# A change to a kernel

A Trainium2 kernel in raw Bass. Each change is traced through the code before it is run; then its result is given, and at the end why.

## The inputs

From the reference program:

~~~python
D_MODEL = 1024
BATCH = 1
SEQ = 256
DEPTH = 1
MEM_LEN = 256
HEAD_DIM = 64
N_HEADS = D_MODEL // HEAD_DIM
N_KV_GROUPS = 4
HEADS_PER_GROUP = N_HEADS // N_KV_GROUPS
CMP_BLOCK = 32
CMP_STRIDE = 16
SEL_BLOCK = 64
SEL_TOP_N = 16
WINDOW = 512
Q_BLOCK = 128
SEL_Q_CHUNK = 16
CONV_CH = D_MODEL
CONV_WIDTH = 31
X_HEADS = 4
X_HEAD_DIM = D_MODEL // X_HEADS
D_FF = int(math.ceil(8 * D_MODEL / 3 / 256)) * 256
REL_BUCKETS = 32
REL_MAX_DIST = 128
EPS = 1e-6
SPLIT_SIZES = (
    2 * CONV_CH,
    N_HEADS * HEAD_DIM,
    N_KV_GROUPS * HEAD_DIM,
    N_KV_GROUPS * HEAD_DIM,
    N_KV_GROUPS * HEAD_DIM,
    N_KV_GROUPS * HEAD_DIM,
    N_KV_GROUPS * HEAD_DIM,
    N_KV_GROUPS * HEAD_DIM,
    3 * N_HEADS,
    D_MODEL,
    D_MODEL,
)
N_IN = sum(SPLIT_SIZES)
SPLIT_POINTS = tuple(int(v) for v in np.cumsum(SPLIT_SIZES)[:-1])
D_MIX = D_MODEL
D_A = D_MIX // 2
D_B = D_MIX - D_A
A_GROUPS = 8
A_GROUP_DIM = D_A // A_GROUPS
CHUNK = 128
B_HEADS = 8
N_KEYS = 128
def setup_inputs(seed=0):
    out = dict(first_inputs(seed))
    for name, value in second_inputs(seed + 1).items():
        if name != "x":
            out[name + "_2"] = value
    return out
def setup_inputs(seed=0):
    import zlib
    import numpy as np
    out = dict(_drawn_inputs(seed))
    spreads = {}
    factors = {'norm_mix_g': 3.104,
     'conv_ln_g': 2.726,
     'norm_x_g': 6.649,
     'ln_v_g_2': 10.55,
     'ln_v_b_2': 9.861,
     'b_spatial_2': 10.412,
     'out_norm_a_g_2': 10.774,
     'out_norm_b_g_2': 10.305,
     'norm2_g_2': 9.936,
     'final_norm_g_2': 8.178,
     'conv_dw_b': 3.234,
     'conv_ln_b': 4.726,
     'norm_ffn_g': 4.305}
    for name, (base, spread) in spreads.items():
        noise = np.random.default_rng([zlib.crc32(name.encode()), seed]).standard_normal(out[name].shape)
        drawn = base * np.exp(spread * noise) if base else spread * noise
        out[name] = __import__('jax').numpy.asarray(drawn.astype(out[name].dtype))
    for name, factor in factors.items():
        out[name] = (out[name] * factor).astype(out[name].dtype)
    return out
~~~

## The kernel

This version passes the check below. Parts that the changes do not touch are left out, as marked.

~~~python
from contextlib import ExitStack
import math
import numpy as np
import concourse.bass as bass
from concourse import mybir
F32 = mybir.dt.float32
F32R = mybir.dt.float32r
U32 = mybir.dt.uint32
ALU = mybir.AluOpType
ACT = mybir.ActivationFunctionType
AX = mybir.AxisListType.X
P = 128
S = 256
TT = S // P
SHIFTS = 16
D = 1024
KC = D // P
RING = 4
# ... lines 19 to 21 left out
G, R, HD = 4, 4, 64
# ... lines 23 to 25 left out
NCMP = (S - CMP_BLOCK) // CMP_STRIDE + 1
XH, XHD = 4, 256
# ... lines 28 to 42 left out
(G_MIX, G_X, G_FFN, G_FINAL, G_NORM1, G_NORM2, CONV_B, CONV_LNG, CONV_LNB, G_OUT2, G_BOTH) = range(11)
def build(nc, stream, xT_d, memT_d, cols_d, dw_d, onehot_d, relb_d, pos_d, w1_d, w2_d, ident_d, iota_d,
          lnv_d, rope_d, wsT_d, bs_d, lc_d, skT_d, fg_d, out_d):
    ctx = ExitStack()
    with ctx:
        def sb(name, shape, dt=F32):
            return ctx.enter_context(nc.sbuf_tensor(name, shape, dt))
        def sem(name):
            return ctx.enter_context(nc.semaphore(name))
        raw = sb("ring_raw", [P, RING, D])
        w_hi = sb("ring_hi", [P, RING, D], F32R)
        w_lo = sb("ring_lo", [P, RING, D], F32R)
        a_hi = sb("operand_hi", [P, KC, S], F32R)
        a_lo = sb("operand_lo", [P, KC, S], F32R)
        h_hi = sb("hidden_hi", [P, 2, S], F32R)
        h_lo = sb("hidden_lo", [P, 2, S], F32R)
        arena = sb("arena", [P, P * S])
        ident = sb("ident", [P, P])
        ones = sb("ones_mean", [P, P])
        cols = sb("gain_columns", [P, 11, KC])
# ... lines 63 to 67 left out
        mx = sb("row_max", [P, 2, 6])
        sums = sb("row_sum", [P, 2, 6])
        rinv = sb("row_scale", [P, 2, 6])
# ... lines 71 to 80 left out
        xT = at(0, KC, S)
# ... lines 82 to 84 left out
        qT = at(8192, KC, S)
# ... lines 86 to 93 left out
        vx = at(25600, TT, D)
# ... lines 95 to 110 left out
        xprob = at(29936, 2, 512)
        xpT = at(4096, 2, 512)
# ... lines 113 to 149 left out
        bank = [ctx.enter_context(nc.psum_tensor(f"bank{b}", [P, 512], F32)) for b in range(8)]
# ... lines 151 to 154 left out
        unit_done = sem("unit_done")
        bank_free = [sem(f"bank_free{b}") for b in range(8)]
# ... lines 157 to 169 left out
        opnd_hi = sem("opnd_hi")
        opnd_ready = sem("opnd_ready")
# ... lines 172 to 191 left out
        conv_act = sem("conv_act")
        y_ready = sem("y_ready")
        xs = sem("xs")
        xs_max = sem("xs_max")
        xs_rinv = sem("xs_rinv")
# ... lines 197 to 202 stand in the diff
        stat_std = sem("stat_std")
        ln2 = sem("ln2")
        mixed = sem("mixed")
        roped = sem("roped")
        qk_t = sem("qk_t")
# ... lines 208 to 224 left out
        fin_copy = sem("fin_copy")
        fin_out = sem("fin_out")
        fg_in = sem("fg_in")
        stored = sem("stored")
        U = FIRST
# ... lines 230 to 235 stand in the diff
        uses, filled, base = [0] * 8, {}, {}
        def emptied(eng, name):
            b, n = filled[name]
            eng.wait_ge(bank_free[b], n)
        block = ctx.enter_context(nc.Block())
        @block.sync
        def _(sp):
# ... lines 243 to 260 left out
        def _(pe):
            def take(b, name=None):
                if uses[b]:
                    pe.wait_ge(bank_free[b], uses[b])
                uses[b] += 1
                if name is not None:
                    filled[name] = (b, uses[b])
            def drained(*banks):
                for b in banks:
                    pe.wait_ge(bank_free[b], uses[b])
            def unit(u):
                pe.wait_ge(lo_ready, u + 1)
            def three(out, wh, wl, xh, xl, start, stop, **kw):
                pe.matmul(out, wh, xh, start=start, stop=False, **kw)
                pe.matmul(out, wh, xl, start=False, stop=False, **kw)
                return pe.matmul(out, wl, xh, start=False, stop=stop, **kw)
            def chunk_ready(k, c):
                pe.wait_ge(opnd_ready, READY[k] - KC + c + 1)
            def project_cols(u, b, name=None, first=None):
                s = u % RING
                unit(u)
                take(b, name)
                for c in range(KC):
                    c0 = slice(c * P, (c + 1) * P)
                    if first is not None:
                        chunk_ready(first, c)
                    m = three(bank[b][:, 0:S], w_hi[:, s, c0], w_lo[:, s, c0], a_hi[:, c, :], a_lo[:, c, :],
                              c == 0, c == KC - 1)
                m.then_inc(unit_done, 1)
            def project_rows(u0, b, name, first=None):
                for t in range(TT):
                    take(b + t, (name, t))
                for j in range(4):
# ... lines 294 to 306 left out
                    m.then_inc(unit_done, 1)
            def operand(k):
                if k in FROM_PSUM:
                    drained(4, 5, 6, 7)
                else:
                    pe.wait_ge(opnd_ready, READY[k])
            def norm(k, b=3):
                take(b, ("norm", k))
                for c in range(KC):
                    pe.wait_ge(norm_sq, SQUARED[k] + c + 1 if k else 1)
                    m = pe.matmul(bank[b][:, 0:S], ones[:], sq[:, c, :], start=c == 0, stop=c == KC - 1)
                m.then_inc(norm_sum, 1)
# ... lines 319 to 326 left out
            cj = 0
# ... lines 328 to 350 left out
            drained(0)
            take(2, "kcmp")
            pe.matmul(bank[2][:, 0:G * NCMP], w2[0:HD, 0, :], cmid[0:HD, 0, :], start=True, stop=True).then_inc(cmp_o, 1)
            drained(1)
# ... lines 355 to 359 left out
            drained(*range(8))
# ... lines 361 to 385 left out
            def nsa_values(hh):
# ... lines 387 to 397 left out
                pe.matmul(o[r, 0:S], vcmp[0:NCMP, gp, r], pcT[0:NCMP, s, :], start=False, stop=True,
                          skip_group_check=True).then_inc(attended, 1)
# ... lines 400 to 411 left out
            m.then_inc(unit_done, 1)
# ... lines 413 to 415 left out
            drained(4, 5)
            for hh in range(NH):
# ... lines 418 to 422 left out
                project_cols(U["gattn"] + hh, 5, ("gate", hh))
            pe.wait_ge(taps, KC * CONV_W)
            take(0, "cmean")
# ... lines 426 to 429 left out
            take(1, "cvar")
            for c in range(KC):
                m = pe.matmul(bank[1][:, 0:S], ones[:], hf[:, c, :], start=c == 0, stop=c == KC - 1)
            m.then_inc(conv_var, 1)
            for k, name in ((O_CONV, "pw"), (O_Y, "wout")):
                operand(k)
                for n in range(8):
# ... lines 437 to 480 stand in the diff
                    pe.wait_ge(bank_free[b], free)
                for c in range(KC):
                    c0 = slice(c * P, (c + 1) * P)
                    if first is not None:
                        chunk_ready(first, c)
                    m = three(bank[b][:, 0:S], w_hi[:, slot, c0], w_lo[:, slot, c0], a_hi[:, c, :], a_lo[:, c, :],
                              c == 0, c == KC - 1)
                m.then_inc(unit_done, 1)
            def ffn_down(u, slot, f, par, first=False, last=False):
                pe.wait_ge(lo_ready, u + 1)
                pe.wait_ge(hid_ready, f + 1)
                for c in range(KC):
                    c0 = slice(c * P, (c + 1) * P)
                    m = three(bank[c // 2][:, (c % 2) * S:(c % 2 + 1) * S], w_hi[:, slot, c0], w_lo[:, slot, c0],
                              h_hi[:, par, :], h_lo[:, par, :], first and c % 2 == 0, last, skip_group_check=True)
                m.then_inc(unit_done, 1)
# ... lines 497 to 500 left out
                        had = uses[b + n] + (1 if (k + 1) % 2 == 0 else 0) + k // 2
                        ffn_up(i * 12 + (u0 + 2 + 3 * k + n), (u0 + 2 + 3 * k + n) % RING, b + n, i * 2 + had)
                    ffn_down(i * 12 + (u0 + 4 + 3 * k), (u0 + 4 + 3 * k) % RING, i * 4 + k, k % 2, first and k == 0)
            u0 = U["ffn"]
# ... lines 505 to 510 stand in the diff
            with pe.Fori(1, 5) as i:
                ffn_four(i)
            f = FC - 1
            u = u0 + 2 + 3 * (f - 1)
# ... lines 515 to 521 left out
            for n, name in enumerate(("ua", "va", "q2", "k2", "v2")):
                project_rows(U[name], 2 * (n % 2), name, O_2 if n == 0 else None)
                if n == 0:
                    norm(N_2, 7)
            pe.wait_ge(ln2, TT)
            pe.wait_ge(const2_in, 96)
            for t in range(TT):
                take(4 + t, ("mixed", t))
# ... lines 530 to 543 left out
            drained(0, 1, 6, 7)
# ... lines 545 to 552 left out
            for h in range(H2):
# ... lines 554 to 563 left out
                drained(2 + s)
# ... lines 565 to 606 left out
            def expert_up(u, slot, b, free, first=None):
                pe.wait_ge(lo_ready, u + 1)
                pe.wait_ge(bank_free[b], free)
                for c in range(KC):
                    c0 = slice(c * P, (c + 1) * P)
# ... lines 612 to 615 left out
                m.then_inc(unit_done, 1)
# ... lines 617 to 747 left out
        def _(act):
# ... lines 749 to 754 left out
            def hi_to(n):
                for u in range(rounded[0], min(n, UNITS)):
                    hi(u, u % RING)
                rounded[0] = max(rounded[0], n)
            def after(ins):
                ins.then_inc(act_seq, 1)
                seq[0] += 1
                act.wait_ge(act_seq, seq[0])
# ... lines 763 to 765 left out
            def copy_cols(name, n, dst, scale=1.0, func=ACT.Copy):
                from_unit(U[name] + n)
                b, _ = filled[(name, n)]
                act.activation(dst, bank[b][:, 0:S], func, scale=scale).then_inc(bank_free[b], 1)
            def copy_rows(name, first, dst, scale=1.0, func=ACT.Copy):
                from_unit(first + 3)
                for t in range(TT):
                    b, _ = filled[(name, t)]
                    act.activation(dst[t], bank[b][:, :], func, scale=scale).then_inc(bank_free[b], 1)
            def norm(k, b=3):
                act.wait_ge(norm_sum, k + 1)
                act.activation(std[:], bank[b][:, 0:S], ACT.Sqrt, bias=eps[:, 0:1]).then_inc(bank_free[b], 1)
            def squares(c):
                act.activation(sq[:, c, :], xT[:, c, :], ACT.Square).then_inc(norm_sq, 1)
            def residual_squares(name):
                for j in range(KC):
                    hi_to(U[name] + j + RING)
                    emptied(act, (name, j))
                    squares(j)
            def scaled_operand(k, gain):
                operand(k, lambda c: xT[:, c, :], lambda c: None, scale=lambda c: cols[:, gain, c:c + 1])
            def operand(k, source, ready, first=0, scale=None):
                hi_to(FIRST_USE[k] + RING - 1)
                act.wait_ge(unit_done, FIRST_USE[k]) if FIRST_USE[k] else None
                for c in range(KC):
                    ready(c)
                    act.activation(a_hi[:, c, :], source(c), ACT.Copy, scale=1.0 if scale is None else scale(c))\
                       .then_inc(opnd_hi, 1)
            def normed_operand(k, n):
                operand(k, lambda c: hf[:, c, :], lambda c: act.wait_ge(norm_out, KC * n + c + 1))
# ... lines 796 to 798 left out
            operand(O_MEM, lambda c: hf[:, c, :], lambda c: act.wait_ge(mem_in, 16))
            act.wait_ge(x_in, 16)
            act.activation(sq, xT, ACT.Square).then_inc(norm_sq, 1)
# ... lines 802 to 804 left out
            act.activation(brow[0:NH, 0:S], bank[2][0:NH, 0:S], ACT.Copy).then_inc(bank_free[2], 1)
# ... lines 806 to 814 left out
            for j in range(KC):
# ... lines 816 to 818 left out
                b, _ = filled[("uconv", 2 * j + 1)]
# ... lines 820 to 831 left out
            for odd in range(2):
                r = slice(odd * HD, (odd + 1) * HD)
                k4 = bank[2][r, 0:G * NCMP].rearrange("p (a o n) -> p a o n", a=2, o=2)[:, :, odd, :]
                ins = act.activation(kcmp[r, :].rearrange("p (a n) -> p a n", a=2), k4, ACT.Copy)
            ins.then_inc(bank_free[2], 1)
# ... lines 837 to 839 left out
            def nsa_exp(hh):
                s = hh % 2
                act.wait_ge(biased, hh + 1)
                for b in range(3):
                    for t in range(TT):
# ... lines 845 to 847 left out
                        ins = act.activation(v, v, ACT.Exp, bias=mx[:, s, k:k + 1], accum_out=sums[:, s, k:k + 1])
                ins.then_inc(exped, 1)
            from_unit(U["gates"])
            for t in range(TT):
                b, _ = filled[("gates", t)]
# ... lines 853 to 858 left out
            def gate_copy(n):
                act.wait_ge(unit_done, U["gattn"] + n + 1)
                dst = gatt[:, n, :] if n < KC else gcon[:, n - KC, :]
                act.activation(dst, bank[5][:, 0:S], ACT.Copy).then_inc(bank_free[5], 1)
            for hh in range(NH):
# ... lines 864 to 867 left out
                act.activation(pT[:, s, 0, :], bank[2][:, 0:384], ACT.Copy).then_inc(bank_free[2], 1)
                act.activation(pT[:, s, 1, :], bank[3][:, 0:384], ACT.Copy).then_inc(bank_free[3], 1)
                act.activation(pcT[0:NCMP, s, :], bank[6 + s][0:NCMP, 0:S], ACT.Copy).then_inc(bank_free[6 + s], 1)
# ... lines 871 to 876 left out
            emptied(act, ("gate", NH - 1))
# ... lines 878 to 881 left out
            for c in range(KC):
                act.wait_ge(conv_ln, c + 1)
                act.activation(sq[:, c, :], hf[:, c, :], ACT.Silu, bias=cols[:, CONV_LNB, c:c + 1]).then_inc(conv_act, 1)
            operand(O_CONV, lambda c: sq[:, c, :], lambda c: act.wait_ge(conv_act, c + 1))
            hi_to(U["wout"] + RING - 1)
            operand(O_Y, lambda c: hf[:, c, :], lambda c: act.wait_ge(y_ready, c + 1))
            residual_squares("wout")
            scaled_operand(O_X, G_X)
            norm(N_X)
            def x_exp(h):
                s = h % 2
                act.wait_ge(xs_max, h + 1)
# ... lines 894 to 921 stand in the diff
                act.activation(act2[:, par, :], act2[:, par, :], ACT.Silu).then_inc(silu_done, 1)
            def ffn_hi(par, f):
                act.wait_ge(ffn_prod, f + 1)
# ... lines 925 to 930 stand in the diff
            with act.Fori(0, 5) as i:
                for k in range(4):
                    u, par = u0 + 2 + 3 * k, (k + 1) % 2
                    hi(i * 12 + (u + 3), (u + 3) % RING)
# ... lines 935 to 941 left out
            hi_to(u + RING)
            ffn_silu(1, n0[2] + 1 + f // 2)
            hi_to(u + 1 + RING)
            ffn_hi(1, f)
            hi_to(U["ua"] + RING - 1)
            for b in range(4):
                emptied(act, ("ffn", b))
                for c in (2 * b, 2 * b + 1):
                    squares(c)
# ... lines 951 to 958 left out
            def copy_scaled(name, dst, col, func=ACT.Copy):
                from_unit(U[name] + 3)
                for t in range(TT):
                    b, _ = filled[(name, t)]
                    act.activation(dst[:, t, :], bank[b][:, :], func, scale=col[:, t:t + 1]).then_inc(bank_free[b], 1)
# ... lines 964 to 969 left out
            for n in range(2):
                for half in range(2):
                    act.wait_ge(qk_t, 2 * n + half + 1)
                    act.activation(qk2T[:, n, 2 * half:2 * half + 2, :].rearrange("p a b -> p (a b)"), bank[6 + half][:, :],
                                   ACT.Copy).then_inc(bank_free[6 + half], 1)
            def exp2(h):
                s = h % 2
                act.wait_ge(s2_biased, h + 1)
                for t in range(TT):
                    v = prob2[:, s, t * S:(t + 1) * S]
                    ins = act.activation(v, v, ACT.Exp, bias=mx[:, s, t:t + 1], accum_out=sums[:, s, t:t + 1])
                ins.then_inc(s2_exp, 1)
            exp2(0)
            for h in range(H2):
# ... lines 984 to 989 left out
                act.activation(pT2[:, s, :], bank[2 + s][:, :], ACT.Copy).then_inc(bank_free[2 + s], 1)
            row_std(stat[:, 4:8], TT + 1)
            for c in range(KC):
                act.wait_ge(mix_t, c + 1)
                b, _ = filled[("mixT", c)]
                act.activation(a_hi[:, c, :], bank[b][:, 0:S], ACT.Copy, scale=cols[:, G_OUT2, c:c + 1]).then_inc(opnd_hi, 1)
# ... lines 996 to 1001 left out
            def subkey_copy(hp):
                act.wait_ge(sk_s, hp + 1)
                b, _ = filled[("sk", hp)]
# ... lines 1005 to 1013 left out
            def early_gelu(i, k):
                u = u0 + k
                hi(i * RING + (u + 3), (u + 3) % RING)
                act.wait_ge(unit_done, i * RING + (u + 1))
# ... lines 1018 to 1023 left out
            for t in range(TT):
                act.activation(pick[:, 2, t, :], pick[:, 2, t, :], ACT.Exp, scale=rcol[:, t:t + 1]).then_inc(c_exp, 1)
# ... lines 1026 to 1034 left out
            def late_gelu(i, k):
                u = u0 + k
                hi(i * RING + (u + 3), (u + 3) % RING)
                act.wait_ge(unit_done, i * RING + (u + 1))
# ... lines 1039 to 1076 left out
        def _(dve):
            split_done, seq = [0], [0]
            def lo(u, slot):
                dve.wait_ge(hi_ready, u + 1)
                dve.tensor_tensor(w_lo[:, slot, :], raw[:, slot, :], w_hi[:, slot, :].bitcast(F32), ALU.subtract)\
                   .then_inc(lo_ready, 1)
            def lo_to(n):
                for u in range(split_done[0], min(n, UNITS)):
                    lo(u, u % RING)
                split_done[0] = max(split_done[0], n)
            def after(ins):
                ins.then_inc(dve_seq, 1)
                seq[0] += 1
                dve.wait_ge(dve_seq, seq[0])
# ... lines 1091 to 1093 left out
            def rstd(b_name):
                emptied(dve, b_name)
                after(dve.reciprocal(std[:], std[:]))
# ... lines 1097 to 1101 left out
            def scaled_rest(k, gain):
                lo_to(FIRST_USE[k] + RING - 1)
                for c in range(KC):
                    dve.wait_ge(opnd_hi, KC * k + c + 1)
                    dve.scalar_tensor_tensor(a_lo[:, c, :], xT[:, c, :], cols[:, gain, c:c + 1], a_hi[:, c, :].bitcast(F32),
                                             ALU.mult, ALU.subtract).then_inc(opnd_ready, 1)
# ... lines 1108 to 1114 left out
            def residual(name):
                for j in range(KC):
                    from_unit(U[name] + j)
                    b, _ = filled[(name, j)]
                    dve.tensor_tensor(xT[:, j, :], bank[b][:, 0:S], xT[:, j, :], ALU.add).then_inc(bank_free[b], 1)
                for j in range(KC):
                    emptied(dve, (name, j))
# ... lines 1122 to 1133 left out
            def glu(j):
                dve.wait_ge(unit_done, U["uconv"] + 2 * j + 2)
                emptied(dve, ("uconv", 2 * j + 1))
                b, _ = filled[("uconv", 2 * j)]
# ... lines 1138 to 1140 left out
            def tap(n):
# ... lines 1142 to 1144 left out
                if k == 0:
                    ins = dve.tensor_scalar(cacc[:, c, :], v, w, cols[:, CONV_B, c:c + 1], ALU.mult, ALU.add)
                else:
                    dve.wait_ge(taps, n - 1)
                    ins = dve.scalar_tensor_tensor(cacc[:, c, :], v, w, cacc[:, c, :], ALU.mult, ALU.add)
                ins.then_inc(taps, 1)
# ... lines 1151 to 1162 left out
            def nsa_bias(hh):
# ... lines 1164 to 1167 left out
                for b in range(2):
                    for t in range(TT):
                        n0, n1 = ((0, P), (P, 384))[t]
                        ins = dve.tensor_tensor_reduce(prob[:, s, 384 * b + n0:384 * b + n1], bank[b][:, n0:n1],
                                                       bias[:, hh, P:S] if t == 0 else bias[:, hh, 0:S], 1.0, MAX_FLOOR,
                                                       ALU.add, ALU.max, mx[:, s, 2 * b + t:2 * b + t + 1])
                    ins.then_inc(bank_free[b], 1)
                for t in range(TT):
                    j0 = CMP_BLOCK - 1 + P * (1 - t)
                    ins = dve.tensor_tensor_reduce(prob[:, s, 768 + t * NCMP:768 + (t + 1) * NCMP],
# ... lines 1178 to 1183 left out
                dve.tensor_scalar(mx[:, s, :], mx[:, s, :], -1.0, None, ALU.mult).then_inc(biased, 1)
            def nsa_scale(hh):
# ... lines 1186 to 1190 left out
                dve.tensor_tensor(r3, r3, gates[:, :, hh, :], ALU.mult).then_inc(scale_ready, 1)
            def nsa_out(c):
                dve.wait_ge(attended, 2 * c + 2)
                b, _ = filled[("o", c)]
                dve.tensor_copy(qT[:, c, :], bank[b][:, 0:S]).then_inc(bank_free[b], 1)
# ... lines 1196 to 1227 left out
            emptied(dve, "cmean")
            dve.tensor_tensor(hf, cacc, cacc, ALU.mult).then_inc(conv_cent, 1)
            dve.wait_ge(conv_var, 1)
            rstd("cvar")
            for c in range(KC):
                dve.scalar_tensor_tensor(hf[:, c, :], cacc[:, c, :], cols[:, CONV_LNG, c:c + 1], std[:], ALU.mult, ALU.mult)\
                   .then_inc(conv_ln, 1)
            dve.wait_ge(gate_sig, 2)
            dve.tensor_tensor(qT, qT, gatt, ALU.mult)
            operand_rest(O_CONV, lambda c: sq[:, c, :])
            for j in range(KC):
                from_unit(U["pw"] + j) if j < KC - 1 else (lo_to(U["wout"] + RING - 1), dve.wait_ge(unit_done, U["wout"]))
                b, _ = filled[("pw", j)]
                dve.tensor_tensor(cacc[:, j, :], bank[b][:, 0:S], gcon[:, j, :], ALU.mult).then_inc(bank_free[b], 1)
                emptied(dve, ("pw", j))
                if j == 0:
                    dve.wait_ge(conv_act, KC)
                dve.tensor_tensor(hf[:, j, :], cacc[:, j, :], qT[:, j, :], ALU.add).then_inc(y_ready, 1)
            operand_rest(O_Y, lambda c: hf[:, c, :])
# ... lines 1247 to 1253 stand in the diff
                   .then_inc(bank_free[b], 1)
# ... lines 1255 to 1281 stand in the diff
                dve.tensor_tensor(act2[:, par, :], bank[4 + 2 * par][:, 0:S], std[:], ALU.mult)\
                   .then_inc(bank_free[4 + 2 * par], 1)
            def ffn_gate(u, par, f, n):
                dve.wait_ge(unit_done, u + 2)
                dve.tensor_tensor(gate[:, par, :], bank[5 + 2 * par][:, 0:S], std[:], ALU.mult)\
                   .then_inc(bank_free[5 + 2 * par], 1)
                dve.wait_ge(silu_done, f + 1)
                dve.wait_ge(bank_free[5 + 2 * par], n)
                dve.tensor_tensor(act2[:, par, :], gate[:, par, :], act2[:, par, :], ALU.mult).then_inc(ffn_prod, 1)
            def hidden_rest(par, hi_sem, ready, n):
# ... lines 1292 to 1299 stand in the diff
            with dve.Fori(0, 5) as i:
                for k in range(4):
                    u, par = u0 + 2 + 3 * k, (k + 1) % 2
                    lo(i * 12 + (u + 3), (u + 3) % RING)
                    ffn_pre(i * 12 + u, par)
                    lo(i * 12 + (u + 4), (u + 4) % RING)
                    ffn_gate(i * 12 + u, par, i * 4 + (k + 1), i * 2 + (n0[1 + 2 * par] + 1 + (k + 1) // 2))
                    hidden_rest(par, hid_hi, hid_ready, i * 4 + (k + 2))
                    lo(i * 12 + (u + 5), (u + 5) % RING)
# ... lines 1309 to 1311 left out
            lo_to(u + RING)
            ffn_pre(u, 1)
            ffn_gate(u, 1, f, n0[3] + 1 + f // 2)
            lo_to(u + 1 + RING)
            hidden_rest(1, hid_hi, hid_ready, FC)
            lo_to(U["ua"] + RING - 1)
            dve.wait_ge(unit_done, U["ua"])
            for b in range(4):
                v = xT[:, 2 * b:2 * b + 2, :].rearrange("p a b -> p (a b)")
                dve.tensor_tensor(v, v, bank[b][:, :], ALU.add).then_inc(bank_free[b], 1)
# ... lines 1322 to 1327 left out
            b, _ = filled[("cols", N_2)]
            dve.tensor_tensor(pcol, bank[6][:, 1:2 * TT:2], pcol, ALU.add).then_inc(bank_free[b], 1)
# ... lines 1330 to 1332 left out
            dve.reciprocal(pcol, pcol).then_inc(col_std, 1)
            dve.wait_ge(col_std, 3)
            dve.tensor_scalar(pcolq, pcol, HD2 ** -0.5, None, ALU.mult).then_inc(col_std, 1)
            lo_to(U["ua"] + RING)
            rstd(("norm", N_2))
            for c in range(KC):
                dve.wait_ge(opnd_ready, READY[O_2] - KC + c + 1)
                dve.scalar_tensor_tensor(xT[:, c, :], xT[:, c, :], cols[:, G_FINAL, c:c + 1], std[:], ALU.mult, ALU.mult)
            lo_to(U["va"] + RING)
            dve.wait_ge(unit_done, U["va"] + 1)
# ... lines 1343 to 1353 left out
            for t in range(TT):
# ... lines 1355 to 1357 left out
                dve.tensor_tensor(va[:, t, :], va[:, t, :], lnv[:, 1, :], ALU.add).then_inc(ln2, 1)
                lo_to(U["q2"] + RING + 1 + t)
            for n, (name, rows) in enumerate((("q2", q2), ("k2", k2))):
                for j in range(4):
                    lo_to(U[name] + j + RING)
                for t in range(TT):
                    emptied(dve, (name, t))
                    x3 = rows[:, t, :].rearrange("p (a b) -> p a b", b=32)
                    xh = rows[:, t, :].rearrange("p (h a b) -> p h a b", a=2, b=32)
                    ca = tmpA[:, t, :].rearrange("p (h a b) -> p h a b", a=2, b=32)
                    sa = tmpB[:, t, :].rearrange("p (h a b) -> p h a b", a=2, b=32)
                    for k, dst in enumerate((tmpA, tmpB)):
                        ins = dve.tensor_tensor(dst[:, t, :].rearrange("p (a b) -> p a b", b=32), x3,
# ... lines 1371 to 1373 left out
                    ins = dve.tensor_tensor(xh[:, :, 1, :], ca[:, :, 1, :], sa[:, :, 0, :], ALU.add)
                    if t == 0:
                        after(ins)
                ins.then_inc(roped, 1)
# ... lines 1378 to 1380 left out
            for t in range(TT):
                emptied(dve, ("ua", t))
                dve.wait_ge(mixed, t + 1)
                for g in range(8):
                    g0 = slice(g * 64, (g + 1) * 64)
                    ins = dve.scalar_tensor_tensor(mix[:, 0, t, g0], bank[4 + t][:, g0], bs[:, g:g + 1], ua[:, t, g0],
                                                   ALU.add, ALU.mult)
                ins.then_inc(bank_free[4 + t], 1)
            def bias2(h):
# ... lines 1390 to 1393 left out
                for t in range(TT):
                    ins = dve.tensor_tensor_reduce(prob2[:, s, t * S:(t + 1) * S], bank[s][:, t * S:(t + 1) * S], lc[:, t, :],
                                                   1.0, -3e38, ALU.add, ALU.max, mx[:, s, t:t + 1])
                ins.then_inc(bank_free[s], 1)
                emptied(dve, ("s2", h))
                dve.tensor_scalar(mx[:, s, 0:TT], mx[:, s, 0:TT], -1.0, None, ALU.mult).then_inc(s2_biased, 1)
            bias2(0)
            for h in range(H2):
# ... lines 1402 to 1407 left out
                for t in range(TT):
                    ins = dve.tensor_scalar(mix[:, 1, t, h * HD2:(h + 1) * HD2], bank[4 + s][:, t * HD2:(t + 1) * HD2],
                                            rinv[:, s, t:t + 1], None, ALU.mult)
                ins.then_inc(bank_free[4 + s], 1)
# ... lines 1412 to 1426 left out
            for c in range(KC):
                dve.wait_ge(opnd_hi, KC * O_MIX2 + c + 1)
                b, _ = filled[("mixT", c)]
# ... lines 1430 to 1498 left out
            def weighted(n, token, half, q):
# ... lines 1500 to 1502 left out
                dve.tensor_tensor(v, w, v, ALU.mult).then_inc(bank_free[6 + q], 1)
# ... lines 1504 to 1521 left out
            def hidden_lo(n, par):
                dve.wait_ge(ehid_hi, n + 1)
                dve.tensor_tensor(h_lo[:, par, :], wall[:, bass.ds(n, 1), :].rearrange("p a t -> p (a t)"),
                                  h_hi[:, par, :].bitcast(F32), ALU.subtract).then_inc(ehid_ready, 1)
# ... lines 1526 to 1551 left out
            dve.wait_ge(unit_done, UNITS)
# ... lines 1553 to 1562 left out
            for t in range(TT):
                dve.scalar_tensor_tensor(fin[:, t, :], fin[:, t, :], sums[:, 0, t:t + 1], fg, ALU.mult, ALU.mult).then_inc(fin_out, 1)
def c_units(w):
    k, n = w.shape
    return w.reshape(KC, P, n // P, P).transpose(2, 1, 0, 3).reshape(n // P, P, D)
# ... lines 1568 to 1576 left out
def kernel(**inputs):
# ... lines 1578 to 1581 left out
    feats = np.concatenate([np.arange(h * HD, (h + 1) * HD) for h in heads])
    w = a["w_in"][0]
    cut = np.cumsum([2 * D, NH * HD] + [G * HD] * 6 + [3 * NH, D, D])
    wu, wq, wkc, wvc, wks, wvs, wkw, wvw, wg, wgc, wga = np.split(w, cut[:-1], axis=1)
    glu = np.stack([wu[:, :D].reshape(D, KC, P), wu[:, D:].reshape(D, KC, P)], axis=2).reshape(D, 2 * D)
    wg = wg.reshape(D, 3, NH)[:, [1, 2, 0]][:, :, heads].reshape(D, 3 * NH)
    gates = np.concatenate([wg, np.zeros((D, P - 3 * NH), np.float32)], axis=1)
    xkv, fin, fout = a["xkv_w"][0], a["ffn_in_w"][0], a["ffn_out_w"][0]
    F = FC * P
    fa, fb, fd = c_units(fin[:, :F]), c_units(fin[:, F:]), fout.reshape(FC, P, D)
    ffn = [fa[0], fb[0]]
    for f in range(1, FC):
        ffn += [fa[f], fb[f], fd[f - 1]]
    ffn.append(fd[FC - 1])
    w2i = a["w_in_2"][0]
    eu = a["expert_u_2"][0].reshape(NEXP, P, KC, P).transpose(0, 3, 2, 1).reshape(NEXP, P, D)
    ev = a["expert_v_2"][0].reshape(NEXP, P, D)
    stream = np.concatenate([
# ... lines 1600 to 1606 stand in the diff
        a["norm_mix_g"][0], a["norm_x_g"][0], a["norm_ffn_g"][0], a["final_norm_g"], a["norm1_g_2"][0], a["norm2_g_2"][0],
        a["conv_dw_b"][0], a["conv_ln_g"][0], a["conv_ln_b"][0],
        np.concatenate([a["out_norm_a_g_2"][0], a["out_norm_b_g_2"][0]]))], axis=1)
    onehot = np.zeros((32, 512), np.float32)
    m = np.arange(S)
# ... lines 1612 to 1614 left out
    lc = np.where(seen > 0, np.log(np.maximum(seen, 1)), NEG).astype(np.float32).reshape(TT, P, S).transpose(1, 0, 2)
    inv = (1.0 / (np.float32(10000.0) ** (np.arange(0, HD2, 2, dtype=np.float32) / np.float32(HD2)))).astype(np.float32)
    ang = np.arange(S, dtype=np.float32)[:, None] * inv[None, :]
    rope = np.stack([np.cos(ang), np.sin(ang)], axis=1).astype(np.float32).reshape(TT, P, 2, 32).transpose(1, 0, 2, 3)
    host = {
        "stream": stream, "xT": chunks(a["x"][0].T), "memT": chunks(a["mem"][0].T), "cols": cols,
        "dw": chunks(a["conv_dw_w"][0].T), "onehot": onehot, "relb": a["rel_bias"][:, heads],
        "pos": a["cmp_pos"][0].transpose(0, 2, 1), "w1": a["cmp_w1"][0].reshape(2, CMP_BLOCK // 2, P, HD).transpose(0, 2, 1, 3).reshape(2, P, -1), "w2": a["cmp_w2"][0],
        "ident": np.eye(P, dtype=np.float32), "iota": np.tile(np.arange(P, dtype=np.float32), (P, 1)),
# ... lines 1624 to 1636 left out
~~~

## The check

Each version is built for the chip and then run in the instruction-level simulator with its race detector on. The run must end, and the outputs must be finite and agree with the reference within bounds. A version can fail by a data race, a semaphore race, a deadlock, NaN or inf, wrong values, a read of memory that it has not written, or a refusal by the build. The simulator fills memory that was never written with NaN and refuses most reads of bytes that still belong to an earlier tile.

## Change 1, to the kernel above

~~~diff
--- before.py
+++ after.py
@@ -197,6 +197,8 @@
         xs_scaled = sem("xs_scaled")
         xpt = sem("xpt")
         xo_done = sem("xo_done")
+        xo_ready = sem("xo_ready")
+        xo_bank = sem("xo_bank")
         hid_hi = sem("hid_hi")
         hid_ready = sem("hid_ready")
         stat_ready = sem("stat_ready")
@@ -230,6 +232,7 @@
         (O_MEM, O_MIX, O_CONV, O_Y, O_X, O_XO, O_FFN, O_2, O_MIX2, O_PEER, O_EXP) = range(11)
         FIRST_USE = [U[n] for n in ("xk", "kc", "pw", "wout", "xq", "xo", "ffn", "ua", "wout2", "wq2", "expert_u")]
         FROM_PSUM = (O_XO, O_MIX2)
+        XO_IN = (2, 4, 5, 4)
         READY = [KC * (k + 1 - sum(f < k for f in FROM_PSUM)) for k in range(11)]
         (N_MIX, N_X, N_FFN, N_2, N_PEER) = range(5)
         SQUARED = [1 + KC * (k - 1) for k in range(6)]
@@ -437,44 +440,78 @@
                     project_cols(U[name] + n, 4 + cj % 4, (name, n))
                     cj += 1
             norm(N_X)
-            for n in range(8):
-                project_cols(U["xq"] + n, 4 + cj % 4, ("xq", n), O_X if n == 0 else None)
-                cj += 1
+            def x_query(n):
+                project_cols(U["xq"] + n, 4 + n % 2, ("xq", n), O_X if n == 0 else None)
             def x_scores(h):
-                take(h % 2, ("xs", h))
+                for k in range(2):
+                    emptied(pe, ("xq", 2 * h + k))
+                take(6, ("xs", h))
                 for t in range(TT):
                     for k in range(2):
-                        m = pe.matmul(bank[h % 2][:, t * S:(t + 1) * S], qT[:, 2 * h + k, t * P:(t + 1) * P],
+                        m = pe.matmul(bank[6][:, t * S:(t + 1) * S], qT[:, 2 * h + k, t * P:(t + 1) * P],
                                       kx[:, 2 * h + k, :], start=k == 0, stop=k == 1)
                 m.then_inc(xs, 1)
-            drained(4, 5, 6, 7)
-            x_scores(0)
-            for h in range(XH):
-                if h + 1 < XH:
-                    x_scores(h + 1)
-                s = h % 2
+            def x_transposes(h):
                 pe.wait_ge(xs_scaled, h + 1)
-                take(2 + s, ("xpt", h))
+                take(7, ("xpt", h))
                 for kt in range(2):
                     for t in range(TT):
-                        m = pe.transpose(bank[2 + s][:, kt * S + t * P:kt * S + (t + 1) * P],
-                                         xprob[:, s, t * S + kt * P:t * S + (kt + 1) * P], ident[:])
+                        m = pe.transpose(bank[7][:, kt * S + t * P:kt * S + (t + 1) * P],
+                                         xprob[:, h % 2, t * S + kt * P:t * S + (kt + 1) * P], ident[:])
                 m.then_inc(xpt, 1)
-                drained(2 + s)
+            def x_values(h):
+                b = XO_IN[h]
+                emptied(pe, ("xpt", h))
+                drained(b)
+                if h == 3:
+                    pe.wait_ge(xo_ready, 4)
                 for k in range(2):
-                    b = 4 + cj % 4
-                    cj += 1
-                    take(b, ("xo_in", 2 * h + k))
                     d0 = h * XHD + k * P
                     for kt in range(2):
-                        m = pe.matmul(bank[b][:, 0:S], vx[:, kt, d0:d0 + P], xpT[:, s, kt * S:(kt + 1) * S],
+                        m = pe.matmul(bank[b][:, k * S:(k + 1) * S], vx[:, kt, d0:d0 + P], xpT[:, h % 2, kt * S:(kt + 1) * S],
                                       start=kt == 0, stop=kt == 1)
                     m.then_inc(xo_done, 1)
-            operand(O_XO)
-            for n in range(8):
-                project_cols(U["xo"] + n, 4 + cj % 4, ("xo", n))
-                cj += 1
-            norm(N_FFN)
+            def x_out(n):
+                u = U["xo"] + n
+                unit(u)
+                pe.wait_ge(xo_ready, max(n + 1, 2))
+                if n == 0:
+                    for b in range(4):
+                        take(b, ("xo", b))
+                xh, xl = (h_hi, h_lo) if n < 2 else (a_hi, a_lo)
+                for c in range(KC):
+                    c0 = slice(c * P, (c + 1) * P)
+                    m = three(bank[c // 2][:, (c % 2) * S:(c % 2 + 1) * S], w_hi[:, u % RING, c0], w_lo[:, u % RING, c0],
+                              xh[:, n, :], xl[:, n, :], n == 0 and c % 2 == 0, n == KC - 1, skip_group_check=True)
+                    if n == KC - 1 and c in (1, 3, 5):
+                        m.then_inc(xo_bank, 1)
+                m.then_inc(unit_done, 1)
+            x_query(0)
+            x_query(1)
+            x_query(2)
+            x_scores(0)
+            x_query(3)
+            x_query(4)
+            x_transposes(0)
+            x_scores(1)
+            x_query(5)
+            x_values(0)
+            x_query(6)
+            x_transposes(1)
+            x_scores(2)
+            x_query(7)
+            x_values(1)
+            x_out(0)
+            x_transposes(2)
+            x_scores(3)
+            x_out(1)
+            x_values(2)
+            x_out(2)
+            x_transposes(3)
+            x_out(3)
+            x_values(3)
+            for n in range(4, 8):
+                x_out(n)
             def ffn_up(u, slot, b, free, first=None):
                 pe.wait_ge(lo_ready, u + 1)
                 if free is not None:
@@ -505,6 +542,7 @@
             base["ffn"] = uses[4:8]
             ffn_up(u0, u0 % RING, 4, uses[4], O_FFN)
             ffn_up(u0 + 1, (u0 + 1) % RING, 5, uses[5])
+            norm(N_FFN)
             for b in range(4):
                 take(b, ("ffn", b))
             ffn_four(0, True)
@@ -894,28 +932,52 @@
                 if h >= 2:
                     act.wait_ge(xpt, h - 1)
                 for t in range(TT):
-                    ins = act.activation(xprob[:, s, t * S:(t + 1) * S], bank[s][:, t * S:(t + 1) * S], ACT.Exp,
+                    ins = act.activation(xprob[:, s, t * S:(t + 1) * S], bank[6][:, t * S:(t + 1) * S], ACT.Exp,
                                          bias=mx[:, s, t:t + 1], accum_out=sums[:, s, t:t + 1])
-                ins.then_inc(bank_free[s], 1)
-            hi_to(U["xo"] + RING - 1)
-            x_exp(0)
-            for h in range(XH):
-                s = h % 2
-                if h + 1 < XH:
-                    x_exp(h + 1)
+                ins.then_inc(bank_free[6], 1)
+            def x_copy(h):
                 act.wait_ge(xpt, h + 1)
                 if h >= 2:
                     act.wait_ge(xo_done, 2 * (h - 1))
-                act.activation(xpT[:, s, :], bank[2 + s][:, :], ACT.Copy).then_inc(bank_free[2 + s], 1)
+                act.activation(xpT[:, h % 2, :], bank[7][:, :], ACT.Copy).then_inc(bank_free[7], 1)
+            def x_hi(h):
                 for k in range(2):
                     c = 2 * h + k
                     act.wait_ge(xo_done, c + 1)
-                    b, _ = filled[("xo_in", c)]
-                    act.activation(a_hi[:, c, :], bank[b][:, 0:S], ACT.Copy).then_inc(opnd_hi, 1)
-            residual_squares("xo")
-            scaled_operand(O_FFN, G_FFN)
-            emptied(act, ("xq", 7))
-            norm(N_FFN)
+                    dst = h_hi if h == 0 else a_hi
+                    act.activation(dst[:, c, :], bank[XO_IN[h]][:, k * S:(k + 1) * S], ACT.Copy).then_inc(opnd_hi, 1)
+            q0, o0 = U["xq"] + RING + 1, U["xo"] + RING + 1
+            hi_to(q0 + 2)
+            x_exp(0)
+            hi_to(q0 + 4)
+            x_copy(0)
+            x_exp(1)
+            hi_to(q0 + 5)
+            x_hi(0)
+            hi_to(q0 + 6)
+            x_copy(1)
+            x_exp(2)
+            hi_to(q0 + 7)
+            act.wait_ge(unit_done, U["xo"])
+            x_hi(1)
+            hi_to(o0)
+            x_copy(2)
+            x_exp(3)
+            hi_to(o0 + 1)
+            x_hi(2)
+            hi_to(o0 + 2)
+            x_copy(3)
+            hi_to(o0 + 3)
+            x_hi(3)
+            hi_to(U["ffn"] + RING - 1)
+            act.wait_ge(unit_done, U["ffn"] - 1)
+            for c in range(KC):
+                emptied(act, ("xo", c // 2))
+                if c == KC - 1:
+                    act.wait_ge(unit_done, U["ffn"])
+                act.activation(a_hi[:, c, :], xT[:, c, :], ACT.Copy, scale=cols[:, G_FFN, c:c + 1]).then_inc(opnd_hi, 1)
+            for c in range(KC):
+                squares(c)
             u0 = U["ffn"]
             def ffn_silu(par, n):
                 act.wait_ge(bank_free[4 + 2 * par], n)
@@ -925,6 +987,8 @@
                 act.activation(h_hi[:, par, :], act2[:, par, :], ACT.Copy).then_inc(hid_hi, 1)
             n0 = base["ffn"]
             hi(u0 + RING - 1, (u0 + RING - 1) % RING)
+            emptied(act, ("xq", 7))
+            norm(N_FFN)
             ffn_silu(0, n0[0] + 1)
             hi(u0 + RING, (u0 + RING) % RING)
             ffn_hi(0, 0)
@@ -1247,7 +1311,7 @@
             residual("wout")
             scaled_rest(O_X, G_X)
             rstd(("norm", N_X))
-            for j in range(8):
+            def x_evict(j):
                 from_unit(U["xq"] + j)
                 b, _ = filled[("xq", j)]
                 dve.scalar_tensor_tensor(qT[:, j, :], bank[b][:, 0:S], XHD ** -0.5, std[:], ALU.mult, ALU.mult)\
@@ -1255,27 +1319,70 @@
             def x_max(h):
                 s = h % 2
                 dve.wait_ge(xs, h + 1)
-                after(dve.tensor_reduce(mx[:, s, 0:TT], bank[s][:, :].rearrange("p (a b) -> p a b", a=TT), AX, ALU.max))
+                after(dve.tensor_reduce(mx[:, s, 0:TT], bank[6][:, :].rearrange("p (a b) -> p a b", a=TT), AX, ALU.max))
                 dve.tensor_scalar(mx[:, s, 0:TT], mx[:, s, 0:TT], -1.0, None, ALU.mult).then_inc(xs_max, 1)
-            lo_to(U["xo"] + RING - 1)
-            x_max(0)
-            for h in range(XH):
-                s = h % 2
-                if h + 1 < XH:
-                    x_max(h + 1)
+            def x_inverse(h):
                 emptied(dve, ("xs", h))
                 if h >= 2:
                     dve.wait_ge(xs_scaled, h - 1)
-                dve.reciprocal(rinv[:, s, 0:TT], sums[:, s, 0:TT]).then_inc(xs_rinv, 1)
+                dve.reciprocal(rinv[:, h % 2, 0:TT], sums[:, h % 2, 0:TT]).then_inc(xs_rinv, 1)
+            def x_lo(h):
                 for k in range(2):
                     c = 2 * h + k
                     dve.wait_ge(opnd_hi, KC * O_XO + c + 1)
-                    b, _ = filled[("xo_in", c)]
-                    dve.tensor_tensor(a_lo[:, c, :], bank[b][:, 0:S], a_hi[:, c, :].bitcast(F32), ALU.subtract)\
-                       .then_inc(bank_free[b], 1)
-            residual("xo")
-            scaled_rest(O_FFN, G_FFN)
-            rstd(("norm", N_FFN))
+                    xh, xl = (h_hi, h_lo) if h == 0 else (a_hi, a_lo)
+                    dve.tensor_tensor(xl[:, c, :], bank[XO_IN[h]][:, k * S:(k + 1) * S], xh[:, c, :].bitcast(F32), ALU.subtract)\
+                       .then_inc(xo_ready, 1)
+            for j in range(3):
+                x_evict(j)
+            x_max(0)
+            lo_to(U["xq"] + 3 + RING)
+            x_inverse(0)
+            x_evict(3)
+            x_evict(4)
+            x_max(1)
+            lo_to(U["xq"] + 5 + RING)
+            x_inverse(1)
+            x_evict(5)
+            lo_to(U["xq"] + 6 + RING)
+            x_lo(0)
+            x_evict(6)
+            x_max(2)
+            lo_to(U["xq"] + 7 + RING)
+            x_inverse(2)
+            x_evict(7)
+            lo_to(U["xo"] + RING)
+            x_lo(1)
+            x_max(3)
+            lo_to(U["xo"] + 1 + RING)
+            x_inverse(3)
+            lo_to(U["xo"] + 2 + RING)
+            x_lo(2)
+            lo_to(U["xo"] + 3 + RING)
+            lo_to(U["xo"] + 4 + RING)
+            x_lo(3)
+            lo_to(U["ffn"] + RING - 1)
+            def x_residual(b):
+                if b < 3:
+                    dve.wait_ge(xo_bank, b + 1)
+                else:
+                    dve.wait_ge(unit_done, U["ffn"])
+                v = xT[:, 2 * b:2 * b + 2, :].rearrange("p a b -> p (a b)")
+                dve.tensor_tensor(v, v, bank[b][:, :], ALU.add).then_inc(bank_free[b], 1)
+            def x_rest(b):
+                emptied(dve, ("xo", b))
+                for c in (2 * b, 2 * b + 1):
+                    dve.wait_ge(opnd_hi, KC * O_FFN + c + 1)
+                    dve.scalar_tensor_tensor(a_lo[:, c, :], xT[:, c, :], cols[:, G_FFN, c:c + 1], a_hi[:, c, :].bitcast(F32),
+                                             ALU.mult, ALU.subtract).then_inc(opnd_ready, 1)
+            x_residual(0)
+            x_residual(1)
+            x_rest(0)
+            x_residual(2)
+            x_rest(1)
+            x_residual(3)
+            x_rest(2)
+            x_rest(3)
             u0, n0 = U["ffn"], base["ffn"]
             def ffn_pre(u, par):
                 dve.wait_ge(unit_done, u + 1)
@@ -1292,8 +1399,9 @@
                 dve.wait_ge(hi_sem, n)
                 dve.tensor_tensor(h_lo[:, par, :], act2[:, par, :], h_hi[:, par, :].bitcast(F32), ALU.subtract)\
                    .then_inc(ready, 1)
+            lo(u0 + RING - 1, (u0 + RING - 1) % RING)
+            rstd(("norm", N_FFN))
             ffn_pre(u0, 0)
-            lo(u0 + RING - 1, (u0 + RING - 1) % RING)
             ffn_gate(u0, 0, 0, n0[1] + 1)
             lo(u0 + RING, (u0 + RING) % RING)
             hidden_rest(0, hid_hi, hid_ready, 1)
@@ -1600,7 +1708,7 @@
         c_units(xkv[:, :D]), r_units(xkv[:, D:D + 512]), r_units(xkv[:, D + 512:]), c_units(wkc), c_units(wvc),
         c_units(glu), c_units(wq[:, feats]), c_units(wks), c_units(wkw), c_units(gates),
         r_units(np.concatenate([wvs, wvw], axis=1)), c_units(wga[:, feats]), c_units(wgc[:, feats]),
-        c_units(a["conv_pw_w"][0][:, feats]), c_units(a["w_out"][0][feats]), c_units(a["xq_w"][0]), c_units(a["xo_w"][0]),
+        c_units(a["conv_pw_w"][0][:, feats]), c_units(a["w_out"][0][feats]), c_units(a["xq_w"][0]), a["xo_w"][0].reshape(KC, P, D),
         np.stack(ffn)] + [r_units(w2i[:, 512 * n:512 * (n + 1)]) for n in range(5)] + [
         c_units(a["w_out_2"][0]), c_units(a["w_query_2"][0]), eu, ev])
     cols = np.stack([chunks(v)[:, :, 0] for v in (
~~~

### Trace

1. Hunks in order.
- Semaphores `xo_ready`, `xo_bank`; table `XO_IN = (2, 4, 5, 4)`.
- PE: xq goes to banks 4/5, scores to bank 6, transposes to bank 7. The values of head h fill both halves of one bank, `XO_IN[h]`. xo becomes accumulation over input chunks into banks 0-3. The order is interleaved, and `norm(N_FFN)` moves after two `ffn_up` calls.
- ACT: `x_exp` on bank 6, `x_copy` on bank 7, `x_hi` into `h_hi` (h=0) or `a_hi`; new FFN operand loop; norm moved.
- DVE: `x_evict`, `x_lo`, `x_residual`, `x_rest`; `rstd` moved.
- Host: `xo_w` as row chunks `reshape(KC, P, D)`.

2. xo arithmetic. Unit n is the 128 input rows of chunk n, all 1024 outputs. `x_out(n)` takes columns `c0` as the stationary operand and `xh[:, n, :]` as the moving one, so output chunk c gains chunk n's part. The layout agrees with `fd`, which `ffn_down` uses identically. Chunks 0 and 1 come from `h_hi`, shape [P, 2, S], so indices 0 and 1 fit; chunks 2-7 come from `a_hi`.

3. Does the start flag lose a half? `n == 0 and c % 2 == 0` clears the bank once, at the even c. The odd c finds clear bits and overwrites, then n=1..7 accumulate. In `x_values`, the start at k=1 clears bits in a bank whose k=0 group has already ended; the Trainium skill's PSUM page says data survive that clear. The numbers hold.

4. Uncounted use of `XO_IN` banks.
- Bank 2: `x_out(0)` retakes it after `pe.wait_ge(xo_ready, max(n + 1, 2))`, which is 2, so both `x_lo(0)` reads are over.
- Bank 4 for h=1: `drained(4)` covers `x_evict(6)`. For h=3, `pe.wait_ge(xo_ready, 4)` covers `x_lo(1)`.
- Bank 5: `drained(5)` covers `x_evict(7)`. `ffn_up` on banks 4 and 5 follows `x_out(7)`, which waited for 8.
Reuse from one head to the next is ordered.

5. Deadlock, with RING = 4 and each `hi` taken as gated by the unit four earlier (its body is left out).
- First trips: xq0 to xq2 need bank 4 emptied once, by `x_evict(0)`. `hi_to(q0 + 2)` reaches xq6, needing xq2, which PE finishes without ACT's later work. `x_scores(0)` needs evicts 0 and 1, both before `x_max(0)`.
- Middle: `hi_to(q0 + 4)` needs xq3 and xq4, whose banks come free with evicts 1 and 2. `x_max(1)` needs `x_scores(1)`, after transposes 0, after `x_inverse(0)` and the scaling, whose code is left out. `x_hi(0)` needs `x_values(0)`, after `x_copy(0)`. `hi_to(q0 + 7)` needs xq7, whose bank comes from evict 5.
- Last: `hi_to(o0 + 3)` needs xo3, which needs `xo_ready` 4 from `x_lo(1)`. `x_values(3)` needs `x_copy(3)`. `x_out(7)` needs 8 from `x_lo(3)`. No cycle appears.

6. Semaphore counts. `xo_ready` rises only on DVE, `xo_bank` only on PE. ACT still gives 8 `opnd_hi` for O_XO, so `KC * O_FFN + c + 1` = 49..56 is met by the right copies. O_XO was already in `FROM_PSUM`, so leaving `opnd_ready` alone matches READY. N_FFN expects `norm_sq` from 9 upward, and the squares supply 10 to 17. SQUARED[2] + c + 1 = 10..17, which agrees.

7. SBUF reuse. `x_hi(1)` writes `a_hi[2]` after `act.wait_ge(unit_done, U["xo"])`, so every xq read is done. `xpT` slot 0 for h=2 waits `xo_done` 2; slot 1 for h=3 waits 4. `rinv` slot reuse waits `xs_scaled`. The FFN copies wait `unit_done` `U["ffn"] - 1`, and chunk 7 additionally `U["ffn"]`, because `x_out(7)` reads `a_hi[:, 7]`. `std` is rewritten after `emptied(act, ("xq", 7))`, the last evict. `h_hi` is rewritten by `ffn_hi(0, 0)`, beyond the xo units.

8. The residual. `m.then_inc(xo_bank, 1)` fires at c = 1, 3, 5, once both halves of a bank are final; bank 3 waits for the unit. DVE thus reads bank 0 while PE writes bank 1: different banks, orderly. `norm(N_FFN)` retakes bank 3 after `x_residual(3)`.

9. Can an engine read an `XO_IN` bank while PE still writes it? In `x_values(0)`, k=0 writes `bank[2][:, 0:256]` and its last matmul does `m.then_inc(xo_done, 1)`, inside the k loop. The next two matmuls write `bank[2][:, 256:512]`. ACT in `x_hi(0)` waits `act.wait_ge(xo_done, c + 1)`, which is 1, then reads `bank[2][:, 0:256]`. Nothing orders that read against the k=1 matmuls. Both touch bank 2, all 128 partitions. Formerly each k had its own bank through `b = 4 + cj % 4`, so this overlap is new.

10. Does another line close it? PE waits on nothing between k=0 and k=1, and ACT's wait value for c=0 is 1, not 2. For h=0, `hi_to(q0 + 5)` may delay ACT, but it needs only xq5, issued before `x_values(0)`; it is no order. For h=3 the waits are 7 and then 8, with the same gap on bank 4. The Trainium skill's PSUM page says a TensorE write and a ScalarE read in one bank and quadrant collide even at disjoint columns, and must be guarded by bank.

11. A second pair in the same place: after `opnd_hi` 41, DVE's `x_lo(0)` reads columns 0:256 of bank 2 while ACT reads 256:512 for c=1. DVE waits only on c's own copy, so ACT and DVE reads share a bank unordered; that page counts reads against reads too. DVE's c=0 read may also meet PE's k=1 writes. A detector working on exact bytes alone would see disjoint columns here; that is the remaining doubt.

12. Weighing. Arithmetic, counts, ring order and buffer reuse all trace clean. What stands out is two halves in one bank released by a per-half `xo_done`, leaving PE against ACT, and ACT against DVE, unordered on banks 2, 4 and 5. The forecast is a PSUM bank conflict, first at head 0 in bank 2; a pass remains possible if only overlapping bytes are tested.

Verdict before the run: it fails with a data race (chance of passing: 42 in 100).

### Result

The version failed with a data race.

~~~text
PsumBankConflict: PSUM bank conflict (core 0): Activation READ(bank2) and the earlier PE WRITE(bank2) both use PSUM bank 2, partitions 0-31, and nothing orders them: the earlier instruction is PE instruction #2454 and engine Activation is only synchronized with PE instructions through #2452.
Prior Instruction I-2970 :  PE Matmult out=[dt.float32@bank2_set+256:[[512, 128], [1, 256]]] in=[dt.float32@arena_set+4352:[[32768, 128], [1, 256]], dt.float32@arena_set+26752:[[32768, 128], [1, 128]]] start_tensor_calc=False stop_tensor_calc=True tile_size=(128, 128) tile_position=(0, 0)  update:S[xo_done]++1
Current Instruction I-7212 : ACT Activation wait:S[xo_done]>=1 out=[dt.float32r@hidden_hi_set:[[512, 128], [1, 256]]] in=[dt.float32@bank2_set:[[512, 128], [1, 256]], 0, 1, 0] func=ActivationFunctionType.Copy  update:S[opnd_hi]++1
~~~

## Trying a fix

Steps 9 and 10 found it: I-7212 in `x_hi(0)` waits `xo_done` >= 1, which covers PE #2452, while #2454 (I-2970) writes bank 2's other half. Both copies need head h's second increment. Step 11's `x_lo` reads need the same guard against ACT.

~~~diff
--- before.py
+++ after.py
@@ -944,5 +944,5 @@
                 for k in range(2):
                     c = 2 * h + k
-                    act.wait_ge(xo_done, c + 1)
+                    act.wait_ge(xo_done, 2 * h + 2)
                     dst = h_hi if h == 0 else a_hi
                     act.activation(dst[:, c, :], bank[XO_IN[h]][:, k * S:(k + 1) * S], ACT.Copy).then_inc(opnd_hi, 1)
@@ -1330,5 +1330,5 @@
                 for k in range(2):
                     c = 2 * h + k
-                    dve.wait_ge(opnd_hi, KC * O_XO + c + 1)
+                    dve.wait_ge(opnd_hi, KC * O_XO + 2 * h + 2)
                     xh, xl = (h_hi, h_lo) if h == 0 else (a_hi, a_lo)
                     dve.tensor_tensor(xl[:, c, :], bank[XO_IN[h]][:, k * S:(k + 1) * S], xh[:, c, :].bitcast(F32), ALU.subtract)\
~~~

ACT now reads after both halves are written, and DVE reads after both ACT copies. No cycle arises: PE waits on nothing between the halves, and ACT's second copy of a head needs nothing from the same head's `x_lo`. All counts stay unchanged, and the next PE write still follows `xo_ready`. The residual reads, guarded by `xo_bank` per whole bank, look sound. The left-out ring and scaling code could still hide a second fault, so a pass is likely but not certain. Chance of passing: 85 in 100.

The patched version passed the check.

The run confirms the patched version ends cleanly under the check; it was not run on a chip. The patch cures the fault: PE's writes, ACT's copies and DVE's reads of a bank now follow one another by waits. It gives up ACT's c=0 copy overlapping the k=1 matmuls. The `x_lo` hunk was not tested alone. `xo_bank` guards banks 0-2; for bank 3 the guard is `dve.wait_ge(unit_done, U["ffn"])`.

## Why change 1 failed

The deciding rule is in the Trainium skill's PSUM page: two engines on one bank and quadrant must be ordered whatever the columns. Before the change, `b = 4 + cj % 4` moved each k to another bank. That page measured a TensorE write against a ScalarE read as `PSUM_COLLISION`, so on a chip an overlap in time would be expected to raise it, and the reader would probably get wrong data (this kernel was not run there).

The trace in hindsight. The forecast was right, and steps 9 and 10 decided it.

Step 5 rested on left-out code: the body of `hi` and the scaling behind `xs_scaled`. The failing run stopped at the bank conflict and left the deadlock trace open; the patched version ran to its end, so no deadlock showed there.

The doubt in steps 11 and 12, whether only overlapping bytes are tested, is settled: the checker goes by bank and partitions. Step 11's second pair, ACT reading c=1 while DVE reads c=0 in one bank, was not reported before the first run stopped. In the patched version DVE waits for both copies of the head, so the pair is ordered there.

To carry over. When a change packs two separately signalled matmul results into one PSUM bank, check that any two engines' accesses to one quadrant of that bank are ordered, two readers included. A reader's wait must cover TensorE's writes there, or those writes must wait for the reader; disjoint columns do not separate the engines.
